# A change to a kernel

A Trainium2 kernel in raw Bass. Each change is traced through the code before it is run; then its result is given, and at the end why.

## The inputs

From the reference program:

~~~python
D_MODEL = 1024
BATCH = 1
SEQ = 512
DEPTH = 1
DEC_BATCH = 8
DEC_SEQ = 8
PAST_LEN = 2048
PAGE_SIZE = 128
N_HEADS = 8
N_KV = 2
HPG = N_HEADS // N_KV
HEAD_DIM = 64
ATTN_WIDTH = N_HEADS * HEAD_DIM
POOL_WIDTH = D_MODEL - ATTN_WIDTH
POOL_WINDOWS = (2, 4, 8, 16)
N_POOL_GROUPS = len(POOL_WINDOWS)
POOL_GROUP = POOL_WIDTH // N_POOL_GROUPS
POOL_HIST = max(POOL_WINDOWS) - 1
BLK = 64
N_SELECT = 16
WINDOW = 512
CMP_HIDDEN = 2 * HEAD_DIM
D_FF = 4 * D_MODEL
Q_BLOCK = 128
KV_WIDTH = N_KV * 2 * HEAD_DIM
PROJ_WIDTH = ATTN_WIDTH + 3 * KV_WIDTH + 3 * N_HEADS + POOL_WIDTH
SPLITS = (ATTN_WIDTH, ATTN_WIDTH + KV_WIDTH, ATTN_WIDTH + 2 * KV_WIDTH,
          ATTN_WIDTH + 3 * KV_WIDTH, ATTN_WIDTH + 3 * KV_WIDTH + 3 * N_HEADS)
BLOCKS_PER_PAGE = PAGE_SIZE // BLK
SCALE = HEAD_DIM ** -0.5
FORCE_SCORE = float(HPG + 1)
NORM_EPS = 1e-6
NEG = -1e30
kernel_name = "hymba_nsa_poolformer_decoder_step"
_drawn_inputs = setup_inputs
def setup_inputs(seed: int = 0) -> dict:
    key = jax.random.key(seed)
    ks = jax.random.split(key, 20)
    n_pages = PAST_LEN // PAGE_SIZE
    n_used = DEC_BATCH * n_pages
    n_pool = n_used + n_used // 4
    wk = min(WINDOW, PAST_LEN)
    nrm = lambda k, shape, scale=1.0: scale * jax.random.normal(k, shape, jnp.float32)
    page_table = jax.random.permutation(ks[0], n_pool)[:n_used].reshape(DEC_BATCH, n_pages).astype(jnp.int32)
    return {
        "x_prompt": nrm(ks[1], (BATCH, SEQ, D_MODEL)),
        "x_sample": nrm(ks[2], (DEC_BATCH, DEC_SEQ, D_MODEL)),
        "cache_cmp": nrm(ks[3], (DEPTH, n_pool, PAGE_SIZE, N_KV, 2, HEAD_DIM)),
        "cache_slc": nrm(ks[4], (DEPTH, n_pool, PAGE_SIZE, N_KV, 2, HEAD_DIM)),
        "state_win": nrm(ks[5], (DEPTH, DEC_BATCH, wk, N_KV, 2, HEAD_DIM)),
        "state_pool": nrm(ks[6], (DEPTH, DEC_BATCH, POOL_HIST, POOL_WIDTH)),
        "page_table": page_table,
        "g_attn": 1.0 + nrm(ks[7], (DEPTH, D_MODEL), 0.05),
        "w_in": nrm(ks[8], (DEPTH, D_MODEL, PROJ_WIDTH), D_MODEL ** -0.5),
        "cmp_pe": nrm(ks[9], (DEPTH, BLK, 2, HEAD_DIM), 0.1),
        "cmp_w1": nrm(ks[10], (DEPTH, 2, BLK, HEAD_DIM, CMP_HIDDEN), (BLK * HEAD_DIM) ** -0.5),
        "cmp_w2": nrm(ks[11], (DEPTH, 2, CMP_HIDDEN, HEAD_DIM), (2.0 / CMP_HIDDEN) ** 0.5),
        "w_pool": nrm(ks[12], (DEPTH, N_POOL_GROUPS, POOL_GROUP, POOL_GROUP), POOL_GROUP ** -0.5),
        "pool_scale": 1.0 + nrm(ks[13], (DEPTH, POOL_WIDTH), 0.1),
        "w_out": nrm(ks[14], (DEPTH, D_MODEL, D_MODEL), D_MODEL ** -0.5),
        "g_mlp": 1.0 + nrm(ks[15], (DEPTH, D_MODEL), 0.05),
        "w_up": nrm(ks[16], (DEPTH, D_MODEL, D_FF), D_MODEL ** -0.5),
        "w_down": nrm(ks[17], (DEPTH, D_FF, D_MODEL), D_FF ** -0.5),
        "g_final": 1.0 + nrm(ks[18], (D_MODEL,), 0.05),
    }
def setup_inputs(seed=0):
    import zlib
    import numpy as np
    out = dict(_drawn_inputs(seed))
    spreads = {}
    factors = {}
    for name, (base, spread) in spreads.items():
        noise = np.random.default_rng([zlib.crc32(name.encode()), seed]).standard_normal(out[name].shape)
        drawn = base * np.exp(spread * noise) if base else spread * noise
        out[name] = __import__('jax').numpy.asarray(drawn.astype(out[name].dtype))
    for name, factor in factors.items():
        out[name] = (out[name] * factor).astype(out[name].dtype)
    return out
~~~

## The kernel

This version passes the check below. Parts that the changes do not touch are left out, as marked.

~~~python
from contextlib import ExitStack
import concourse.bass as bass
from concourse import mybir
import numpy as np
ALU = mybir.AluOpType
ACT = mybir.ActivationFunctionType
AX = mybir.AxisListType
F32 = mybir.dt.float32
F32R = mybir.dt.float32r
BF16 = mybir.dt.bfloat16
I32 = mybir.dt.int32
U32 = mybir.dt.uint32
P = 128
D = 1024
KT_D = D // P
SEQ = 512
# ... lines 17 to 19 left out
TOK = SEQ + NS
HALF = TOK // 2
PTILES = SEQ // P
# ... lines 23 to 26 left out
HD = 64
NKV = 2
HPG = 4
NH = NKV * HPG
KV = NKV * 2 * HD
BLK = 64
NBLK = PAST // BLK
PBLK = SEQ // BLK
# ... lines 35 to 42 left out
UEXT = HIST + SEQ
# ... lines 44 to 46 left out
SCALE = HD ** -0.5
EPS = 1e-6
NEG = -1e30
# ... lines 50 to 52 left out
CHUNK_L = 8
CHUNKS = BLK // CHUNK_L
RING = 4
CHUNKF = CHUNK_L * KV
QUAD = 4
SLOTF = 5 * QUAD * KV
# ... lines 59 to 70 stand in the diff
    t["cmpm"] = (dist >= 0).astype(float).reshape(P, -1)
    t["slopes"] = np.broadcast_to(2.0 ** -(np.arange(NH) + 1.0), (P, NH))
    t["corr"] = np.stack([np.broadcast_to(w / np.minimum(w, np.arange(16) + 1.0), (P, 16)) for w in POOLW],
                         1).reshape(P, -1)
    t["spread8"] = (p[:, None] == np.arange(64)[None] % 8).astype(float)
    t["hmask"] = (p[:, None] // 8 == np.arange(NH)[None]).astype(float)
    t["page4"] = (p[:, None] // 32 == np.arange(4)[None]).astype(float)
    t["page64"] = (p[:, None] // 2 == np.arange(64)[None]).astype(float)
    t["stack17"] = (p[:, None] % 32 == np.arange(17)[None]).astype(float)
    t["quad"] = (p % 32)[:, None].astype(float)
    t["chunk"] = ((p % 2) * CHUNKS)[:, None] + np.arange(CHUNKS)[None] * 1.0
    seq, g, h, tt = p // 64, (p // 32) % 2, (p // 8) % 4, p % 8
    head = g * HPG + h
    slope = 2.0 ** -(head + 1.0)
    end = 64 * (np.arange(NBLK) + 1) - 1
    t["s_cmp"] = -slope[:, None] * (PAST + tt[:, None] - end[None])
    same = (seq[:, None] == seq[None]) & (g[:, None] == g[None]) & (tt[:, None] == tt[None])
    t["headsum"] = same.astype(float)
    t["headrow"] = (head[:, None] == np.arange(NH)[None]).astype(float)
    tok = np.arange(NS)
    pair = np.arange(NB_SEQ // 2)
    d = tt[:, None, None] - (tok % 8)[None, None]
    ok = ((2 * pair[None, :, None] + seq[:, None, None]) == (tok // 8)[None, None]) & (d >= 0)
    t["s_new"] = np.where(ok, -slope[:, None, None] * d, NEG).reshape(P, -1)
    sel = np.zeros((P, len(pair), P))
    for a in pair:
        sel[(2 * a + seq) * 8 + tt, a, p] = 1.0
    t["tokrow"] = sel.reshape(P, -1)
    small = {k: np.ascontiguousarray(v, dtype=np.float32) for k, v in t.items()}
    big = {}
    pos = (np.arange(4)[:, None, None] * 512 + 4 * p[None, None, :] + np.arange(4)[None, :, None]).reshape(-1)
    big["s_slc"] = -slope[:, None] * (PAST + tt[:, None] - pos[None])
    r = (4 * p[None, :] + np.arange(4)[:, None]).reshape(-1)
    dw = WINDOW + tt[:, None] - r[None]
    big["s_win"] = np.where((dw >= 0) & (dw < WINDOW), -slope[:, None] * dw, NEG)
    i = np.arange(NBLK)
    big["before"] = np.broadcast_to((i[None, :] < i[:, None]).astype(float).reshape(1, -1), (P, NBLK * NBLK))
    big = {k: np.ascontiguousarray(v, dtype=np.float32) for k, v in big.items()}
    return small, big
def columns(t):
    at, out = 0, {}
# ... lines 112 to 117 left out
def view(v, *shape):
    if len(shape) == 1:
        return v
    names = "abcd"[:len(shape)]
    return v.rearrange(f"p ({' '.join(names)}) -> p {' '.join(names)}", **dict(zip(names, shape)))
LOW = KT_D * (ROWW + HPG * P)
# ... lines 124 to 129 left out
    at, out = start, {}
# ... lines 131 to 134 left out
def addresses():
    small, _ = tables()
    cw = columns(small)[1]
    core, low = stack(0, (("consts", cw), ("hT", KT_D * TOK), ("mixT", KT_D * TOK), ("small", 160), ("cols", 20),
                          ("zeros", 320), ("ones", P)))
    attention, zone = stack(low + LOW, (("rowsT", TILES * ROWW), ("qT", HPG * TOK), ("kT", 2 * TOK),
                                        ("kcT", NB_SEQ * NBLK + PBLK), ("vcw", (NB_SEQ + 1) * P), ("w2", 2 * HD),
                                        ("peT", BLK), ("gates", TILES * 24), ("grow", 12), ("tab", NB_SEQ * PAGES),
# ... lines 143 to 145 left out
    def sb(name, at, shape, dt=F32):
        return nc.alloc_sbuf_tensor_at(name, shape, dt, offset=SBUF0 + 4 * at)
    return sb
def place(nc, ctx, m):
    sb, a = placer(nc), addresses()
    small, _ = tables()
    m.ccols, cw = columns(small)
    m.consts = sb("consts", a["consts"], [P, cw])
    m.hT = sb("hT", a["hT"], [P, KT_D, TOK])
    m.mixT = sb("mixT", a["mixT"], [P, KT_D, TOK])
    m.small = sb("small", a["small"], [P, 160])
    m.cols = sb("cols", a["cols"], [P, 20])
    m.zeros = sb("zeros", a["zeros"], [1, 640], BF16)
    m.ones = sb("ones", a["ones"], [P, P])
    m.low = sb("low", a["low"], [P, LOW])
# ... lines 161 to 167 stand in the diff
    m.x = sb("px", zone, [P, TILES, D])
    m.xh = sb("pxh", zone + 5120, [P, KT_D, TOK], F32R)
    m.xl = sb("pxl", a["mixT"], [P, KT_D, TOK], F32R)
    m.rows_h = [sb("rows_ah", low, [P, KT_D, RA], F32R), sb("rows_bh", low + 6144, [P, KT_D, RB], F32R)]
    m.rows_l = [sb("rows_al", low + 3072, [P, KT_D, RA], F32R), sb("rows_bl", zone + 9728, [P, KT_D, RB], F32R)]
    m.rows_raw = [sb("rows_araw", zone + 12992, [P, KT_D, RA]), sb("rows_braw", zone + 16064, [P, KT_D, RB])]
# ... lines 174 to 185 left out
    m.rb = sb("prb", a["kT"], [P, TOK])
    m.tf = sb("tab_f", a["kT"] + TOK, [P, P])
    m.t2 = sb("tab_g", a["kT"] + TOK + P, [P, P])
    m.colrows = sb("colrows", a["kT"] + TOK + 2 * P, [20, P])
    m.diag = sb("diag", a["qT"], [P, TILES, P])
def place_attention(nc, m):
# ... lines 192 to 195 left out
    m.qT = sb("qT", a["qT"], [P, HPG, TOK])
    m.kT = sb("kT", a["kT"], [P, 2, TOK])
# ... lines 198 to 201 left out
    m.w2 = sb("w2", a["w2"], [P, 2, HD])
    m.peT = sb("peT", a["peT"], [P, BLK])
    m.gates = sb("gates", a["gates"], [P, TILES, 24])
# ... lines 205 to 209 left out
    def at(a, *shape):
        n = int(np.prod(shape))
        return view(m.low[:, a:a + n] if a < LOW else m.zone[:, a - LOW:a - LOW + n], *shape)
# ... lines 213 to 222 left out
    m.w1l = [sb(f"w1l{s}", z + WORK - LOW + 2048 * s + 1024, [P, CHUNK_L, HID], F32R) for s in range(2)]
    m.pe_in = at(WORK + 10240, P)
    m.hx = at(LOW + 1088, 2, 2, NB_SEQ * NBLK + PBLK)
    m.ht = at(LOW, 2, 2, NB_SEQ * NBLK + PBLK)
    m.slot = [at(SLOTF * s + (s // 2) * (LOW - 2 * SLOTF), 5, QUAD, KV) for s in range(4)]
# ... lines 228 to 234 stand in the diff
    m.spT = [at(w + 1536 + 512 * s, 512) for s in range(3)]
    m.spX = at(w + 3072, 384)
    m.big = at(w + 3456, bw)
    m.qs = at(w + 7040, NB_SEQ * HD)
    m.imp, m.selb = at(w + 7552, 32), at(w + 7584, 32)
    m.o_sb = at(w + 7616, P)
    m.sp = [at(w + 7744, 2720), m.rowsT[:, 0:4, :].rearrange("p a b -> p (a b)")[:, 0:2720]]
    m.skT = [m.kT[:, s, 0:SEQ] for s in range(2)] + m.spT[0:2]
    m.gt, m.eq = (m.qT[:, 2 * s:2 * s + 2, 0:SEQ].rearrange("p c (a b) -> p c a b", b=NBLK) for s in range(2))
def place_mlp(nc, m):
    sb, a = placer(nc), addresses()
    at, _ = stack(a["low"] + LOW, (("xh", KT_D * TOK), ("xl", KT_D * TOK), ("wh", 4 * KT_D * P), ("wl", 4 * KT_D * P),
                                   ("ah", KT_D * TOK), ("al", KT_D * TOK), ("tmp", 4 * TOK), ("norm", 2 * TOK)))
# ... lines 248 to 256 left out
def const(m, name):
    a, n = m.ccols[name]
    return m.consts[:, a:a + n]
def bigconst(m, name):
    a, n = m.bcols[name]
    return m.big[:, a:a + n]
def keys(m, i, br, n=P):
# ... lines 264 to 271 stand in the diff
    eng.indirect_dma_start(m.slot[2 * (n % 2) + e][:, x, :, :].rearrange("p q c -> p (q c)"), None, cache,
                           bass.IndirectOffsetOnAxis(ap=m.idx_slc[:, at:at + 1], axis=0))\
       .then_inc(sems.slc_in[n % 2][x], 16)
def load_window(eng, m, s, b, sems):
    eng.dma_start(m.slot[s][:, 4, :, :].rearrange("p q c -> p (q c)"),
                  m.state_win[0, b].rearrange("(p q) g c d -> p (q g c d)", q=QUAD)).then_inc(sems.win_in[s // 2], 16)
def project(nc, m, sems, sem):
    pb = m.pb
    ident = const(m, "ident")
# ... lines 281 to 301 left out
    ss, rstd = m.small[:, 0:TILES], m.small[:, 8:8 + TILES]
    var = m.small[:, 16:16 + TILES]
    ga, psc = m.cols[:, 0:8], m.cols[:, 16:20]
    pgc = m.small[:, 56:58]
    pgs = m.small[:, 64:96]
    first = lambda i: 0 if i < PTILES else NS
    NU = 8
    def raw_unit(u):
        if u < 4:
            return m.u_raw[:, :, PG * u:PG * u + PG]
        return m.q_raw.rearrange("p k (g j d) -> p k j g d", g=NKV, j=HPG)[:, :, u - 4]
    def slot_unit(slots, u):
        v = slots[u % 4][:, :, :]
        return v if u < 4 else v.rearrange("p k (g d) -> p k g d", g=NKV)
    def half(v, hf):
        return v[:, HALF * hf:HALF * hf + HALF]
    def on_sync(sp):
# ... lines 319 to 332 left out
        sp.dma_start(m.tab[:, :], m.page_table.rearrange("(o b) n -> o (b n)", o=1).broadcast_to([P, P]))\
# ... lines 334 to 355 left out
        cgd = lambda v: v.rearrange("p (c g d) -> p g c d", c=2, g=NKV)
        for i in range(PTILES):
            for br, po in ((1, m.o_pslc), (2, m.o_pwin)):
                for g in range(NKV):
                    sp.dma_start(po[0, 0, P * i:P * i + P, g], cgd(m.rowsT[:, i, KV * br:KV * br + KV])[:, g])\
                      .then_inc(states_out, 16)
        for g in range(NKV):
# ... lines 363 to 373 left out
    def on_gpsimd(pool):
        pool.memset(m.zeros[:, :], 0.0).then_inc(sems.cleared, 1)
        pool.memset(m.ones[:, :], 1.0).then_inc(sems.cleared, 1)
# ... lines 377 to 460 left out
    def on_vector(dve):
# ... lines 462 to 501 left out
        def mix(gi, steps):
# ... lines 503 to 515 left out
            dve.tensor_tensor(src[:, HIST:HIST + 16], src[:, HIST:HIST + 16],
                              const(m, "corr")[:, 16 * gi:16 * gi + 16], ALU.mult).then_inc(pool_step, 1)
# ... lines 518 to 549 left out
        dve.tensor_scalar(var, ss, 1.0 / D, EPS, ALU.mult, ALU.add).then_inc(norm_step, 1)
        dve.wait_ge(norm_step, STD)
        dve.reciprocal(rstd, rstd).then_inc(norm_step, 1)
# ... lines 553 to 564 left out
        dve.tensor_tensor(t2.rearrange("p (a k) -> p a k", k=4), tf.rearrange("p (a k) -> p a k", k=4),
                          const(m, "page4").unsqueeze(1).broadcast_to([P, 32, 4]), ALU.mult).then_inc(idx_step, 1)
        dve.wait_ge(idx_step, 2)
        dve.tensor_reduce(pgs, t2.rearrange("p (a k) -> p a k", k=4), AX.X, ALU.add).then_inc(idx_step, 1)
        dve.wait_ge(idx_step, 3)
        dve.tensor_scalar(m.idx_slc[:, :], pgs, 32.0, const(m, "quad"), ALU.mult, ALU.add).then_inc(idx_step, 1)
        dve.tensor_tensor(t2.rearrange("p (a k) -> p a k", k=64), tf.rearrange("p (a k) -> p a k", k=64),
                          const(m, "page64").unsqueeze(1).broadcast_to([P, 2, 64]), ALU.mult).then_inc(idx_step, 1)
        dve.wait_ge(idx_step, 5)
        dve.tensor_reduce(pgc, t2.rearrange("p (a k) -> p a k", k=64), AX.X, ALU.add).then_inc(idx_step, 1)
        dve.wait_ge(idx_step, 6)
        dve.scalar_tensor_tensor(out=m.idx_cmp[:, :, :], in0=pgc.unsqueeze(2).broadcast_to([P, 2, CHUNKS]),
                                 scalar=2.0 * CHUNKS,
                                 in1=const(m, "chunk").unsqueeze(1).broadcast_to([P, 2, CHUNKS]),
                                 op0=ALU.mult, op1=ALU.add).then_inc(idx_step, 1)
        dve.wait_ge(rb_step, RB_SUMMED)
        dve.tensor_copy(m.rb[:, 0:SEQ], pb[0][:, :])
        dve.tensor_copy(m.rb[:, SEQ:TOK], pb[1][:, 0:NS]).then_inc(rb_step, 1)
# ... lines 583 to 612 left out
        dve.tensor_scalar(m.gates[:, 0:PTILES, :], m.gates[:, 0:PTILES, :], 1.0, None, ALU.add).then_inc(gate_step, 1)
# ... lines 614 to 617 left out
        dve.reciprocal(m.gates[0:NS, PTILES, :], m.gates[0:NS, PTILES, :]).then_inc(gate_step, 1)
# ... lines 619 to 712 left out
def load_chunk(eng, m, sems, ck):
# ... lines 714 to 718 left out
def load_w1(eng, m, sems, ck):
# ... lines 720 to 723 left out
def compress(nc, m, sems, sem):
    pb = m.pb
# ... lines 726 to 759 left out
    def on_scalar(act):
# ... lines 761 to 770 left out
        for br in range(2):
            act.wait_ge(kt_turned, br + 1)
            act.activation(m.kT[:, br, 0:SEQ], pb[5 + br][:, :], ACT.Copy, scale=-1.0).then_inc(kt_kept, 1)
# ... lines 774 to 812 left out
    def on_vector(dve):
# ... lines 814 to 832 left out
        for c in range(2):
# ... lines 834 to 836 left out
            dve.scalar_tensor_tensor(out=m.ht[:, c], in0=m.ht[:, c], scalar=1 / GELU_K, in1=m.hx[:, c],
                                     op0=ALU.add, op1=ALU.mult).then_inc(gelu, 1)
        for c in range(2):
            dve.wait_ge(gtanh, c + 1)
            dve.scalar_tensor_tensor(out=m.hx[:, c], in0=m.ht[:, c], scalar=1.0, in1=m.hx[:, c], op0=ALU.add,
# ... lines 842 to 851 left out
    def on_tensor(pe):
# ... lines 853 to 870 left out
        for c in range(2):
            pe.matmul(pb[2 + c][:, 0:P], m.zeros[0:1, 0:P], m.zeros[0:1, P:2 * P], start=True, stop=True)
        def turn(u):
# ... lines 874 to 883 left out
            for q in range(2):
                for hg in range(4):
                    at = KV * (2 * (u % CU) + q) + P * (hg % 2)
                    for r in range(2):
                        half = slice(64 * r, 64 * r + 64)
# ... lines 889 to 892 left out
        def hidden(u):
            ck = u // CU
            half = [slice(HD * c, HD * c + HD) for c in range(2)]
# ... lines 896 to 909 left out
        def hidden_prompt(ck):
            for a in range(CHUNK_L):
                l, j = CHUNK_L * ck + a, a % 4
                for c in range(2):
                    half = slice(HD * c, HD * c + HD)
                    last = pe.matmul(pb[2 + c][32 * j:32 * j + 17, 0:P], m.blkp[half, l, :],
                                     m.w1[ck % 2][half, a, :], start=False, stop=False, skip_group_check=True,
                                     tile_position=(HD * c, 32 * j))
# ... lines 918 to 920 left out
        for u in range(UNITS + 1):
# ... lines 922 to 927 left out
            if u == UNITS - 1:
                pe.wait_ge(phid, PSUM_KEPT)
                for c in range(2):
                    last = pe.matmul(pb[3][:, 256 + 17 * c:273 + 17 * c], m.p16[c], const(m, "stack17"),
# ... lines 932 to 935 left out
        for g in range(2):
            last = pe.matmul(pb[0][HD * g:HD * g + HD, 0:NBT + PBLK], m.w2[:, 0, :], m.hx[:, 0, g, :],
# ... lines 938 to 940 left out
        for b in range(NB_SEQ + 1):
            n = NBLK if b < NB_SEQ else PBLK
            for g in range(2):
                last = pe.matmul(pb[1 + b // 4][0:n, P * (b % 4) + HD * g:P * (b % 4) + HD * g + HD],
                                 m.hx[:, 1, g, NBLK * b:NBLK * b + n], m.w2[:, 1, :], start=True, stop=True)
            if b in (3, 7, 8):
                last.then_inc(kc_mm, 1)
    return on_sync, on_gpsimd, on_scalar, on_vector, on_tensor
# ... lines 949 to 955 stand in the diff
    kc_ready, c_scored, c_step, c_exp, c_ready, c_turned, ct_ready = (
        sem("kc_ready"), sem("c_scored"), sem("c_step"), sem("c_exp"), sem("c_ready"),
        sem("c_turned"), sem("ct_ready"))
    U = 2 * PTILES
    AHEAD = 4
    tile = lambda v: PTILES - 1 - (v % U) // 2
    width = lambda v: P * (tile(v) + 1)
    branch = lambda v: v % 2
    nm = lambda v: m.small[:, 2 * (v % 4):2 * (v % 4) + 2]
    su = lambda v: m.small[:, 8 + 2 * (v % 4):8 + 2 * (v % 4) + 2]
    cst, csum = m.small[:, 32:64], m.small[:, 64:96]
    heads = [P, PTILES, NH, PBLK]
    cc4 = m.cc.rearrange("p (i h n) -> p i h n", i=PTILES, h=NH)
    KC0 = NB_SEQ * NBLK
    def per_head(v):
        return v.rearrange("p (i h) -> p i h", h=NH)
    with nc.Block() as block:
        @block.sync
        def _(sp):
            for b in range(4):
                load_window(sp, m, b, b, sems)
        @block.gpsimd
        def _(pool):
            pool.memset(m.kc2, 0.0).then_inc(sems.cleared, 1)
# ... lines 980 to 988 stand in the diff
        @block.scalar
# ... lines 990 to 997 stand in the diff
                act.wait_ge(p_turned, j * U + (v + 1))
                act.activation(m.cpT[v % 2][:, 1, 0:width(v)], pb[5][:, 0:width(v)], ACT.Copy).then_inc(kept_act, 1)
            def body(j, last):
                for u in range(U):
                    if not last or u + 1 < U:
                        keep_turned(j, u + 1)
                    if u == U - 1:
                        act.wait_ge(o_done, j + 1)
                        act.activation(m.mixT[:, j, 0:SEQ], pb[6][:, :],
                                       ACT.Copy).then_inc(o_kept, 1)
                    if not last or u + AHEAD < U:
                        exponent(j, u + AHEAD)
            exponent(0, 0)
            act.wait_ge(c_step, 3)
            act.activation(m.cc, m.cc, ACT.Exp).then_inc(c_exp, 1)
            act.wait_ge(c_scored, 2)
            act.activation(m.vrep[0:64, :], pb[6][0:64, 0:P], ACT.Copy).then_inc(ct_ready, 1)
            exponent(0, 1)
            for v in range(2, AHEAD):
                exponent(0, v)
            keep_turned(0, 0)
            for j in range(HPG):
# ... lines 1020 to 1051 stand in the diff
            def body(j, last):
                for u in range(U):
                    if not last or u + 1 < U:
                        keep_turned(j, u + 1)
                    if not last or u + AHEAD < U:
# ... lines 1057 to 1064 stand in the diff
                last = dve.tensor_copy(m.kc2[a:a + HD, PBLK * g:PBLK * g + PBLK], m.kcT[a:a + HD, KC0:KC0 + PBLK])
            last.then_inc(kc_ready, 1)
# ... lines 1067 to 1073 stand in the diff
            for g in range(2):
                c = cc4[:, :, HPG * g:HPG * g + HPG, :]
                last = dve.tensor_tensor(c, c, pb[7][:, 0:256].rearrange("p (i j g n) -> p g i j n", i=PTILES, j=HPG,
                                                                         g=2)[:, g], ALU.add)
            last.then_inc(c_step, 1)
            dve.wait_ge(c_step, 1)
            dve.tensor_reduce(per_head(cst), cc4, AX.X, ALU.max).then_inc(c_step, 1)
            dve.wait_ge(c_step, 2)
            dve.tensor_tensor(cc4, cc4, per_head(cst).unsqueeze(3).broadcast_to(heads), ALU.subtract)\
# ... lines 1083 to 1085 left out
            dve.tensor_tensor(cc4, cc4, const(m, "cmpm").rearrange("p (i n) -> p i n", n=PBLK).unsqueeze(2)
                              .broadcast_to(heads), ALU.mult).then_inc(c_step, 1)
            dve.wait_ge(c_step, 4)
            dve.tensor_reduce(per_head(csum), cc4, AX.X, ALU.add).then_inc(c_step, 1)
# ... lines 1090 to 1093 left out
            dve.reciprocal(csum, csum).then_inc(c_step, 1)
            sums(0, 2)
            dve.wait_ge(c_step, 7)
            dve.tensor_tensor(per_head(csum), per_head(csum), m.gates[:, 0:PTILES, 0:NH], ALU.mult)\
# ... lines 1098 to 1100 left out
            dve.tensor_tensor(cc4, cc4, per_head(csum).unsqueeze(3).broadcast_to(heads), ALU.mult)\
# ... lines 1102 to 1108 left out
            heads_first = [64, HPG, NKV, HD]
            dve.tensor_tensor(m.vst[0:64].rearrange("p j (g d) -> p j g d", g=NKV),
                              m.vrep[0:64, :].rearrange("p (g d) -> p g d", g=NKV).unsqueeze(1).broadcast_to(heads_first),
                              const(m, "hmask")[0:64, :].rearrange("p (g j) -> p j g", g=NKV).unsqueeze(3)
                              .broadcast_to(heads_first), ALU.mult).then_inc(vst_staged, 1)
            for j in range(HPG):
                body(j, j == HPG - 1)
        @block.tensor
# ... lines 1117 to 1128 stand in the diff
                if v >= 1:
                    pe.wait_ge(kept_dve, j * U + v)
                    pe.wait_ge(kept_act, j * U + v)
                n = tile(v) + 1
                for g in range(2):
                    for k in range(n):
                        to = 64 * (n * g + k)
                        for h in range(2):
                            half = slice(64 * h, 64 * h + 64)
                            last = pe.transpose(pb[4 + h][:, to:to + 64], m.cp[v % 4][half, g, P * k:P * k + P],
                                                ident[half, half])
                last.then_inc(p_turned, 1)
            def values(j, u):
                i, br = tile(u), branch(u)
                pe.wait_ge(kept_dve, j * U + (u + 1))
                pe.wait_ge(kept_act, j * U + (u + 1))
                if u == 0:
                    if j:
                        pe.wait_ge(o_kept, j)
                out = lambda g: pb[6][HD * g:HD * g + HD, P * i:P * i + P]
                for k in range(i + 1):
                    for g in range(2):
                        last = pe.matmul(out(g), values_at(m, k, br)[:, HD * g:HD * g + HD],
                                         m.cpT[u % 2][:, :, 64 * ((i + 1) * g + k):64 * ((i + 1) * g + k) + 64],
                                         start=(br == 0 and k == 0), stop=False,
                                         skip_group_check=True)
                if br == 1:
                    for g in range(2):
                        last = pe.matmul(out(g), m.vst[0:64, j, HD * g:HD * g + HD], m.ccT[0:64, P * i:P * i + P],
                                         start=False, stop=True, skip_group_check=True)
                if u == U - 1:
# ... lines 1160 to 1168 stand in the diff
            scores(0, 1)
            pe.wait_ge(kc_ready, 1)
            for i in range(PTILES):
                for j in range(HPG):
                    a = 64 * i + 16 * j
                    last = pe.matmul(pb[7][:, a:a + 16], m.qT[:, j, P * i:P * i + P], m.kc2, start=True, stop=True)
            last.then_inc(c_scored, 1)
            pe.matmul(pb[6][0:64, 0:P], const(m, "spread8")[0:PBLK, :], m.vc[0:PBLK, NB_SEQ, :], start=True, stop=True)\
              .then_inc(c_scored, 1)
            for v in range(2, AHEAD):
# ... lines 1179 to 1184 left out
            pe.wait_ge(vst_staged, 1)
            for j in range(HPG):
                body(j, j == HPG - 1)
def sample(nc, m, sems, sem):
    pb = m.pb
    ident = const(m, "ident")
# ... lines 1191 to 1196 left out
    c_step, c_exp, p_cmp, imp_mm, sel_step, selb_ready, pre_ready = (
        sem("sc_step"), sem("sc_exp"), sem("p_cmp"), sem("imp_mm"), sem("sel_step"), sem("selb_ready"),
        sem("s_pre_ready"))
    rank, win_summed, summed, mx_ready, exped = sem("rank"), sem("win_summed"), sem("s_summed"), sem("mx_ready"), sem("s_exped")
    p_turned, pt_act, pt_dve, v_done = sem("s_p_turned"), sem("pt_act"), sem("pt_dve"), sem("v_done")
    f_step, o_step, merged, o_turned, o_kept = (
        sem("f_step"), sem("o_step"), sem("merged"), sem("so_turned"), sem("so_kept"))
    sm = m.small
# ... lines 1205 to 1211 left out
    ORDER = (0, 4, 1, 2, 3)
    X = len(ORDER)
    UN = 2 * X
    VN = X + 1
# ... lines 1216 to 1218 left out
    def pack(eng, n, u):
        x, e = ORDER[u // 2], u % 2
        if e == 0 or PACKER[u - 1] != PACKER[u]:
            if x < 4:
                eng.wait_ge(sems.slc_in[n % 2][x], 32 * (n // 2 + 1))
            else:
                eng.wait_ge(sems.win_in[n % 2], 32 * (n // 2 + 1))
        if UN * n + u >= 3:
            eng.wait_ge(k_turned, UN * n + u - 2)
        dst = m.kst[(UN * n + u) % 3].rearrange("p (a d) -> p a d", d=HD)
        src = m.slot[2 * (n % 2) + e][:, x].rearrange("p q (g k) -> p (q g) k", g=NKV)[:, :, 0:HD]
        if PACKER[u] == "act":
            eng.activation(dst, src, ACT.Copy).then_inc(packed["act"], 1)
        else:
            eng.tensor_copy(dst, src).then_inc(packed[PACKER[u]], 1)
    def count_packed(n, u):
        return n * PACKER.count(PACKER[u]) + PACKER[:u + 1].count(PACKER[u])
    with nc.Block() as block:
        @block.sync
        def _(sp):
# ... lines 1239 to 1243 left out
            sp.wait_ge(v_done, VN * (NPAIR - 2) + X)
# ... lines 1245 to 1247 left out
        def _(pool):
            pool.memset(m.qs, 0.0).then_inc(sems.cleared, 1)
            for n in range(NPAIR):
# ... lines 1251 to 1255 left out
                if n >= 2:
                    pool.wait_ge(p_turned, VN * (n - 1))
                for x in range(4):
                    pool.tensor_tensor(
                        m.sp[n % 2][:, 512 * x:512 * x + 512].rearrange("p (m b q) -> p m b q", m=4, b=8),
                        bigconst(m, "s_slc")[:, 512 * x:512 * x + 512].rearrange("p (m b q) -> p m b q", m=4, b=8),
                        m.selb[:, 8 * x:8 * x + 8].unsqueeze(1).unsqueeze(3).broadcast_to([P, 4, 8, 16]),
                        ALU.add).then_inc(pre_ready, 1)
# ... lines 1264 to 1270 left out
        def _(act):
# ... lines 1272 to 1276 left out
            def keep_output(n):
                act.wait_ge(o_turned, n + 1)
                for g in range(2):
                    a = HD * g
                    last = act.activation(
                        m.mixT[a:a + HD, 0:HPG, SEQ + 2 * DEC * n:SEQ + 2 * DEC * (n + 1)]
                        .rearrange("p h (e t) -> p e h t", e=2),
                        pb[5][a:a + HD, OT:OT + P].rearrange("p (e g h t) -> p e g h t", e=2, g=2, h=HPG)[:, :, g],
                        ACT.Copy)
                last.then_inc(o_kept, 1)
            def exponents(n):
                act.wait_ge(mx_ready, n + 1)
                act.activation(m.sp[n % 2][:, 0:NSL], m.sp[n % 2][:, 0:NSL], ACT.Exp, bias=nmx(n)[:, 0:1],
                               accum_out=ssum(n)[:, 0:1])
                act.activation(m.sp[n % 2][:, WIN0:CMP0], m.sp[n % 2][:, WIN0:CMP0], ACT.Exp, bias=nmx(n)[:, 1:2],
                               accum_out=ssum(n)[:, 1:2]).then_inc(exped, 1)
            for n in range(NPAIR + 1):
# ... lines 1294 to 1307 left out
                if n >= 1:
                    for i in range(3):
                        act.wait_ge(p_turned, VN * (n - 1) + i + 1)
# ... lines 1311 to 1323 left out
        def _(dve):
# ... lines 1325 to 1336 left out
            dve.tensor_reduce(m.grow[:, :], gt12, AX.X, ALU.add).then_inc(g_step, 1)
# ... lines 1338 to 1349 left out
            def compressed(n):
                cmpp = m.sp[n % 2][:, CMP0:CMP0 + NBLK]
                dve.wait_ge(c_exp, n + 1)
                dve.reciprocal(csum, csum).then_inc(c_step, 1)
                dve.wait_ge(c_step, n * C_STEPS + 3)
                dve.tensor_scalar(cmpp, cmpp, csum, None, ALU.mult).then_inc(p_cmp, 1)
            def select(n):
# ... lines 1357 to 1371 left out
                dve.tensor_tensor(m.eq, m.eq, bigconst(m, "before").rearrange("p (c a b) -> p c a b", c=2, b=NBLK),
                                  ALU.mult).then_inc(sel_step, 1)
                dve.wait_ge(sel_step, n * SEL_STEPS + 4)
                dve.tensor_tensor(m.gt, m.gt, m.eq, ALU.add).then_inc(sel_step, 1)
                dve.wait_ge(sel_step, n * SEL_STEPS + 5)
                if n:
                    dve.wait_ge(pre_ready, 4 * n)
# ... lines 1379 to 1381 left out
                dve.tensor_scalar(m.selb, m.selb, N_SELECT - 1.5, NEG, ALU.is_ge, ALU.mult).then_inc(selb_ready, 1)
            def merge(n):
                dve.wait_ge(exped, n + 1)
                dve.reciprocal(ssum(n), ssum(n)).then_inc(f_step, 1)
# ... lines 1386 to 1397 left out
            for n in range(NPAIR + 1):
                if n < NPAIR:
# ... lines 1400 to 1404 left out
                    dve.wait_ge(scored, X * n + 2)
                    dve.tensor_tensor_reduce(m.sp[n % 2][:, WIN0:WIN0 + WINDOW], bigconst(m, "s_win"), pb[4][:, :],
                                             1.0, -3e38, ALU.add, ALU.max, mx(n)[:, 5:6]).then_inc(win_summed, 1)
                    for x in range(4):
                        dve.wait_ge(pre_ready, n * 4 + x + 1)
                        dve.wait_ge(scored, X * n + ORDER.index(x) + 1)
                        a = 512 * x
                        dve.tensor_tensor_reduce(m.sp[n % 2][:, a:a + 512], m.sp[n % 2][:, a:a + 512], pb[x][:, :],
                                                 1.0, -3e38, ALU.add, ALU.max, mx(n)[:, x:x + 1]).then_inc(summed, 1)
# ... lines 1414 to 1416 left out
                    dve.tensor_reduce(nmx(n)[:, 1:2], mx(n)[:, 5:7], AX.X, ALU.max, negate=True).then_inc(mx_ready, 1)
                if n >= 1:
                    for i in range(3, VN):
                        dve.wait_ge(p_turned, VN * (n - 1) + i + 1)
# ... lines 1421 to 1429 left out
        def _(pe):
# ... lines 1431 to 1480 left out
            def turn_probs(n, i):
                if i == 0:
                    pe.wait_ge(exped, n + 1)
# ... lines 1484 to 1497 left out
                last.then_inc(p_turned, 1)
            def values(n, i):
                if i < 3:
                    pe.wait_ge(pt_act, 3 * n + i + 1)
                else:
                    pe.wait_ge(pt_dve, 3 * n + i - 2)
                if i == 0:
                    pe.wait_ge(win_summed, min(n + 2, NPAIR))
                    if n:
                        pe.wait_ge(merged, n)
                out = lambda e, r: pb[4][64 * e:64 * e + 64, P * r:P * r + P]
                for mm in range(QUAD if i < X else 0):
                    for e in range(2):
                        last = pe.matmul(out(e, int(ORDER[i] == 4)).rearrange("p (g d) -> p g d", g=NKV),
                                         m.spT[i % 3][:, P * mm + 64 * e:P * mm + 64 * e + 64],
                                         m.slot[2 * (n % 2) + e][:, ORDER[i], mm, :]
                                         .rearrange("p (g k) -> p g k", g=NKV)[:, :, HD:2 * HD],
                                         start=(i == 0 and mm == 0), stop=False, skip_group_check=True)
                if i == X:
                    for e in range(2):
                        pe.matmul(out(e, 2), m.spX[0:NBLK, 2 * P + 64 * e:2 * P + 64 * e + 64], m.vc[:, 2 * n + e, :],
                                  start=False, stop=False, skip_group_check=True)
                        for br in range(2):
                            last = pe.matmul(out(e, br), m.spX[0:NS, P * br + 64 * e:P * br + 64 * e + 64],
                                             values_at(m, PTILES, br, NS), start=False, stop=(br == 1),
                                             skip_group_check=True)
                last.then_inc(v_done, 1)
# ... lines 1525 to 1549 left out
def load_w_out(eng, m, sems, s):
    dst = m.raw_w[s]
    src = m.w_out[0][:, 512 * s:512 * s + 512]
    for g in range(2):
        eng.dma_start(dst[HD * g:HD * g + HD, 0:HPG, :],
                      src[256 * g:256 * g + 256, :].rearrange("(j d) n -> d j n", d=HD)).then_inc(sems.ring_in[s], 16)
    eng.dma_start(dst[:, HPG:KT_D, :], src[512:D, :].rearrange("(k p) n -> p k n", p=P)).then_inc(sems.ring_in[s], 16)
def mlp(nc, m, sems, sem):
    pb = m.pb
# ... lines 1559 to 1581 left out
    with nc.Block() as block:
        @block.sync
        def _(sp):
            sp.dma_start(m.gfin, m.g_final.rearrange("(o d) -> o d", o=1).broadcast_to([P, D])).then_inc(gf_in, 16)
# ... lines 1586 to 1604 left out
        def _(pool):
            for n in range(1, KT_D - 1):
# ... lines 1607 to 1609 left out
                pool.tensor_tensor(sqsum, sqsum, m.sq[n % 2], ALU.add).then_inc(sq_added, 1)
            for n in range(1, KT_D - 1):
# ... lines 1612 to 1614 left out
                pool.tensor_tensor(sqsum, sqsum, m.sq[n % 2], ALU.add).then_inc(sq_added, 1)
# ... lines 1616 to 1672 left out
        def _(dve):
# ... lines 1674 to 1699 left out
            dve.reciprocal(m.rb, m.rb).then_inc(rb_ready, 1)
# ... lines 1701 to 1735 left out
            dve.tensor_scalar(yv, pb[0][:, 0:TILES], 1.0 / D, EPS, ALU.mult, ALU.add).then_inc(y_norm, 1)
            dve.wait_ge(y_norm, Y_STD)
            dve.reciprocal(yv, yv).then_inc(y_norm, 1)
# ... lines 1739 to 1822 left out
def build(nc, m):
    with ExitStack() as ctx:
        place(nc, ctx, m)
        def sem(name):
            return ctx.enter_context(nc.semaphore(name))
# ... lines 1828 to 1883 left out
~~~

## The check

Each version is built for the chip and then run in the instruction-level simulator with its race detector on. The run must end, and the outputs must be finite and agree with the reference within bounds. A version can fail by a data race, a semaphore race, a deadlock, NaN or inf, wrong values, a read of memory that it has not written, or a refusal by the build. The simulator fills memory that was never written with NaN and refuses most reads of bytes that still belong to an earlier tile. The race detector takes semaphore waits and drains, with what follows from them, as order. Queue order serves between TensorE's matmuls and transposes, except in the row-tile case below; on another engine it does not order a compute instruction's write after an earlier compute instruction's read, whatever the distance. It also counts as data races, when nothing orders them, two engines on one PSUM bank and 32-partition quadrant, reads included; two matmuls from different row tiles of one tiling mode into one bank and quadrant; and two Pool instructions in which different Q7 cores both read or both write the same 16 partitions, the cores being counted from each operand's start partition. A wait on an engine's compute instruction covers its earlier compute instructions. Most reads of SBUF or PSUM bytes last written under another tensor's name are refused, padding included.

## Change 1, to the kernel above

~~~diff
--- before.py
+++ after.py
@@ -59,12 +59,23 @@
 GELU_C, GELU_K = 0.7978845608028654, 0.044715
 def rows(i):
     return P if i < PTILES else NS
+def halves(v):
+    bits = (np.ascontiguousarray(v, dtype=np.float32).view(np.uint32) >> 16).astype(np.uint16)
+    return bits.view(np.float32)
 def tables():
     t = {}
     p = np.arange(P)
     t["ident"] = np.eye(P)
-    x = np.arange(SEQ)[None, :] - (SEQ - P)
-    t["negd"] = np.where(x <= p[:, None], x - p[:, None], NEG)
+    x = np.arange(SEQ) - (SEQ - P)
+    left, right = np.zeros((P, HPG, P)), np.zeros((P, SEQ))
+    for g in range(NKV):
+        slope = 2.0 ** -(HPG * g + np.arange(HPG) + 1.0)
+        left[64 * g] = slope[:, None] * p[None]
+        left[64 * g + 1:64 * g + 3] = -slope[None, :, None]
+        right[64 * g:64 * g + 3] = np.ones(SEQ), x % P, x - x % P
+    future = [np.where(p[None] > p[:, None] % 64 + 64 * h, -NEG, 0.0) for h in range(2)]
+    pick = [(p[None] == p[:, None] % 64 + 64 * h).astype(float) for h in range(2)]
+    t["pen"] = halves(np.concatenate([left.reshape(P, -1), right] + future + pick, axis=1))
     q = np.arange(SEQ).reshape(PTILES, P).T[:, :, None]
     dist = q - (64 * (np.arange(PBLK)[None, None, :] + 1) - 1)
     t["cmpd"] = np.where(dist >= 0, -dist, NEG).reshape(P, -1)
@@ -161,7 +172,12 @@
     m.raw_w = [view(m.low[:, 4096 * s:4096 * s + 4096], KT_D, 512) for s in range(2)]
     m.gfin = m.low[:, 8192:8192 + D]
     m.sq = [m.low[:, 9216 + TOK * s:9216 + TOK * (s + 1)] for s in range(2)]
-    m.pb = [ctx.enter_context(nc.psum_tensor(f"bank{i}", [P, 512], F32)) for i in range(8)]
+    m.banks = ctx.enter_context(nc.psum_tensor("banks", [P, 8, 512], F32))
+    m.pb = [m.banks[:, i, :] for i in range(8)]
+    pen = const(m, "pen").bitcast(BF16)
+    m.pen_q = view(pen[:, 0:HPG * P], HPG, P)
+    m.pen_k = pen[:, 512:1024]
+    m.future, m.pick = view(pen[:, 1024:1280], 2, P), view(pen[:, 1280:1536], 2, P)
 def place_project(nc, m):
     sb, a = placer(nc), addresses()
     low, zone = a["low"], a["zone"]
@@ -228,7 +244,6 @@
     w = WORK
     m.cp = [at(w + 1024 * s, 2, 512) for s in range(4)]
     m.cpT = [at(w + 4096 + 1024 * s, 2, 512) for s in range(2)]
-    m.pre = at(w + 6144, 2, 512)
     m.vst, m.ccT, m.cc = at(w + 7168, HPG, P), at(w + 7680, 512), at(w + 8192, 256)
     m.vrep, m.kc2 = at(w + 8448, P), at(w + 8704, 16)
     m.kst = [at(w + 512 * s, 512) for s in range(3)]
@@ -264,8 +279,6 @@
     return m.rowsT[0:n, i, KV * (br + 1):KV * (br + 1) + P]
 def values_at(m, i, br, n=P):
     return m.rowsT[0:n, i, KV * (br + 1) + P:KV * (br + 2)]
-def hold(eng, m, k):
-    eng.memset(m.small[:, 150 + k:151 + k], 0.0)
 def load_pages(eng, m, n, e, x, sems):
     cache = m.cache_slc.rearrange("l n (r q) g c d -> (l n r) (q g c d)", q=QUAD)
     at = (2 * n + e) * 4 + x
@@ -949,7 +962,7 @@
 def prompt(nc, m, sems, sem):
     pb = m.pb
     ident = const(m, "ident")
-    pre_ready, vst_staged, rec = sem("pre_ready"), sem("vst_staged"), sem("rec")
+    vst_staged = sem("vst_staged")
     scored, smax, exped, scl_ready = sem("scored"), sem("smax"), sem("exped"), sem("scl_ready")
     scaled, p_turned, kept_act, kept_dve = sem("scaled"), sem("p_turned"), sem("kept_act"), sem("kept_dve")
     o_done, o_kept = sem("o_done"), sem("o_kept")
@@ -980,9 +993,12 @@
             loads = [(n, e, x) for n in range(2) for x in range(4) for e in range(2)]
             for t in range(HPG * U):
                 pool.wait_ge(scl_ready, t + 1)
-                v = t % U
-                pool.tensor_tensor(m.cp[v % 4][:, :, 0:width(v)], m.cp[v % 4][:, :, 0:width(v)],
-                                   su(v).unsqueeze(2).broadcast_to([P, 2, width(v)]), ALU.mult).then_inc(scaled, 1)
+                j, v = t // U, t % U
+                for g in range(2):
+                    a = NH * (1 + branch(v)) + HPG * g + j
+                    last = pool.tensor_scalar(m.cp[v % 4][:, g, 0:width(v)], m.cp[v % 4][:, g, 0:width(v)],
+                                              su(v)[:, g:g + 1], m.gates[:, tile(v), a:a + 1], ALU.mult, ALU.mult)
+                last.then_inc(scaled, 1)
                 if 1 <= t <= len(loads):
                     n, e, x = loads[t - 1]
                     load_pages(pool, m, n, e, x, sems)
@@ -990,8 +1006,10 @@
         def _(act):
             def exponent(j, v):
                 act.wait_ge(smax, j * U + (v + 1))
+                if j * U + v >= 4:
+                    act.wait_ge(p_turned, j * U + (v - 3))
                 for g in range(2):
-                    last = act.activation(m.cp[v % 4][:, g, 0:width(v)], m.cp[v % 4][:, g, 0:width(v)], ACT.Exp,
+                    last = act.activation(m.cp[v % 4][:, g, 0:width(v)], pb[2 * (v % 2) + g][:, 0:width(v)], ACT.Exp,
                                           bias=nm(v)[:, g:g + 1], scale=-1.0, accum_out=su(v)[:, g:g + 1])
                 last.then_inc(exped, 1)
             def keep_turned(j, v):
@@ -1020,32 +1038,13 @@
                 body(j, j == HPG - 1)
         @block.vector
         def _(dve):
-            def stage_penalties(j):
-                for g in range(2):
-                    last = dve.tensor_scalar(m.pre[:, g, :], const(m, "negd"),
-                                             const(m, "slopes")[:, j + HPG * g:j + HPG * g + 1], -1.0, ALU.mult,
-                                             ALU.mult)
-                last.then_inc(pre_ready, 1)
             def sums(j, v):
-                w = width(v)
-                if v % U == 0:
-                    dve.wait_ge(pre_ready, j + (v // U + 1))
                 dve.wait_ge(scored, j * U + (v + 1))
-                if v >= 4:
-                    dve.wait_ge(p_turned, j * U + (v - 3))
-                hold(dve, m, v % U)
-                for g in range(2):
-                    last = dve.tensor_tensor_reduce(m.cp[v % 4][:, g, 0:w], m.pre[:, g, SEQ - w:SEQ],
-                                                    pb[2 * (v % 2) + g][:, 0:w], 1.0, 3e38, ALU.add, ALU.min,
-                                                    nm(v)[:, g:g + 1])
-                last.then_inc(smax, 1)
+                dve.tensor_reduce(nm(v), m.banks[:, 2 * (v % 2):2 * (v % 2) + 2, 0:width(v)], AX.X, ALU.min)\
+                   .then_inc(smax, 1)
             def factors(j, v):
                 dve.wait_ge(exped, j * U + (v + 1))
-                a = NH * (1 + branch(v))
-                gt = m.gates[:, tile(v), a:a + NH].rearrange("p (g h) -> p g h", g=2)[:, :, j + v // U]
-                dve.reciprocal(su(v), su(v)).then_inc(rec, 1)
-                dve.wait_ge(rec, j * U + (v + 1))
-                dve.tensor_tensor(su(v), su(v), gt, ALU.mult).then_inc(scl_ready, 1)
+                dve.reciprocal(su(v), su(v)).then_inc(scl_ready, 1)
             def keep_turned(j, v):
                 dve.wait_ge(p_turned, j * U + (v + 1))
                 dve.tensor_copy(m.cpT[v % 2][:, 0, 0:width(v)], pb[4][:, 0:width(v)]).then_inc(kept_dve, 1)
@@ -1057,8 +1056,6 @@
                         sums(j, u + AHEAD)
                     if not last or u + AHEAD - 1 < U:
                         factors(j, u + AHEAD - 1)
-                    if not last and u == AHEAD - 1:
-                        stage_penalties(j + 1)
             dve.wait_ge(sems.cleared, 3)
             for g in range(2):
                 a = HD * g
@@ -1067,7 +1064,6 @@
             dve.tensor_tensor(cc4, const(m, "cmpd").rearrange("p (i n) -> p i n", n=PBLK).unsqueeze(2)
                               .broadcast_to(heads), const(m, "slopes").unsqueeze(1).unsqueeze(3).broadcast_to(heads),
                               ALU.mult).then_inc(c_ready, 1)
-            stage_penalties(0)
             sums(0, 0)
             dve.wait_ge(c_ready, 1)
             dve.wait_ge(c_scored, 1)
@@ -1117,12 +1113,20 @@
         def _(pe):
             def scores(j, v):
                 i, w = tile(v), width(v)
-                if v >= 2:
-                    pe.wait_ge(smax, j * U + (v - 1))
+                bank = lambda g: pb[2 * (v % 2) + g]
+                side = [slice(HD * g, HD * g + HD) for g in range(2)]
+                if j * U + v >= 2:
+                    pe.wait_ge(exped, j * U + (v - 1))
                 for g in range(2):
-                    a = HD * g
-                    last = pe.matmul(pb[2 * (v % 2) + g][:, 0:w], m.qT[a:a + HD, j + v // U, P * i:P * i + P],
-                                     m.kT[a:a + HD, branch(v), 0:w], start=True, stop=True)
+                    pe.matmul(bank(g)[:, 0:w], m.pen_q[side[g], (j + v // U), :], m.pen_k[side[g], SEQ - w:SEQ],
+                              start=True, stop=False)
+                for h in range(2):
+                    for g in range(2):
+                        pe.matmul(bank(g)[:, w - P:w], m.pick[side[g], h, :], m.future[side[g], h, :], start=False,
+                                  stop=False)
+                for g in range(2):
+                    last = pe.matmul(bank(g)[:, 0:w], m.qT[side[g], (j + v // U), P * i:P * i + P],
+                                     m.kT[side[g], branch(v), 0:w], start=False, stop=True)
                 last.then_inc(scored, 1)
             def turn(j, v):
                 pe.wait_ge(scaled, j * U + (v + 1))
@@ -1160,9 +1164,9 @@
                     last.then_inc(o_done, 1)
             def body(j, last):
                 for u in range(U):
-                    values(j, u)
                     if not last or u + 1 < U:
                         turn(j, u + 1)
+                    values(j, u)
                     if not last or u + AHEAD < U:
                         scores(j, u + AHEAD)
             scores(0, 0)
~~~

### Trace

1. Hunks in order.
   - Tables: `halves` is added, and const `negd` (512 columns) becomes `pen` (1536 bf16 packed in 768 fp32 columns).
   - Place: eight PSUM tensors become one `m.banks` [128, 8, 512] with `m.pb[i]` as views. `pen` is bitcast into `pen_q`, `pen_k`, `future`, `pick`.
   - Attention: `m.pre` and `hold` are removed.
   - Prompt semaphores: `pre_ready` and `rec` are removed.
   - Pool: a two-scalar `tensor_scalar` per g uses `su` and `gates`.
   - ACT: exp reads PSUM banks 0-3 and writes `cp`, with a new `p_turned` wait.
   - DVE: `sums` is one `tensor_reduce` over two banks, and `factors` is only the reciprocal.
   - PE: `scores` does four accumulating matmuls per bank and waits on `exped`. `body` issues `turn(u+1)` before `values(u)`.

2. Is the packing right? `concatenate` gives 512+512+2·128+2·128 = 1536 columns. The top 16 bits become uint16, and `.view(np.float32)` gives [128, 768]. Bitcast slices 0:512, 512:1024, 1024:1280 and 1280:1536 match that order, with element 0 in the low half both ways. Are the values exact in bf16? p ≤ 127 needs 7 bits and is scaled by a power of two. x % 128 ≤ 127, and x − x%128 is one of −384, −256, −128, 0. All survive truncation. 1e30 is truncated slightly, which is harmless. No fp32 word is a NaN pattern, since the high halves are ordinary bf16 values.

3. Does the product equal the old penalty? The old one was −slope·(x−p) = slope·(p−x), added to q·(−k). The new one, for side g, has rows 64g to 64g+2: slope·p·1 − slope·(x%P) − slope·(x−x%P) = slope·(p−x). The other rows are zero and are loaded as part of `consts`. Column SEQ−w+n is x = n−128i, so p−x = 128i+p−n, the distance. Slope index HPG·g+j agrees with the old `j + HPG * g`.
   Mask: out[m, n] = Σ pick[k,h,m]·future[k,h,n]. Only k%64 = m%64 with h = m//64 contributes, giving 1e30 where n > m, in columns w−128 to w. That is the diagonal block, and the earlier blocks hold no future key. The minimum and `scale=-1.0, bias=nm` still give exp(min − s). Values agree.

4. Accumulation flags. The first matmul, `start=True` on `[:, 0:w]` with M=128, clears the bank's bits over all four quadrants and sets them on columns 0..w−1. The `pick` matmuls with `start=False` therefore add, and so does the final q·k. The two groups open at once lie in banks 2(v%2) and 2(v%2)+1, so neither clears the other. The PSUM page's warning about two groups in one bank does not apply.
   Row tiles: side g=0 is rows 0-63 and g=1 is rows 64-127. Each bank receives only one of them, for every v, so two row tiles never share a bank here. bf16 and fp32 operands are paired alike within each matmul, and the output is fp32. How the group bookkeeping treats a narrower middle matmul is not printed; bank-wise it sits inside the open group.

5. Bank reuse. `scores(v)` waits `exped` ≥ jU+v−1, meaning tile v−2 has been exponentiated. For v=2 the wait is 1; for v=3 it is 2; for j=1, v=4 it is 11, which is tile 10 of the flat order, two before 12. ACT's exp waited `smax` of that tile, so the DVE reduce of the bank also finished. While ACT reads pair v%2, PE writes only the other pair. DVE and ACT on the same pair are ordered by `smax`. For tiles 0 and 1, the banks belong to an earlier phase. Closed by `pe.wait_ge(exped, j * U + (v - 1))`.

6. `cp` and the statistics. ACT now writes `cp[v%4]` after `p_turned` ≥ jU+v−3: tile v−4 is transposed, and that turn waited for `scaled`, which followed the Pool reads of `su` and `gates`. So the overwrites of both `cp` and `su` are ordered. For tile 4 the wait is 1; for j=3, v=7 it is 28. `nm(v)` is overwritten by `sums(v+4)`, which waits `scored`; that score waited for `exped` of tile v+2, later than ACT's read for tile v. Ordered. `reciprocal(su)` waits `exped`, and Pool waits `scl_ready`. Dropping `rec` drops a single-writer chain whose second instruction is gone too.

7. Pool operands. `su(v)[:, g:g+1]` and `gates[:, tile, a:a+1]` are both fp32 [128,1] in SBUF. a = NH(1+br)+4g+j reproduces the old (g h) index at j. Gates are finished in an earlier phase. All operands start at partition 0, so the core mapping is one to one, and the two g halves touch different bytes. `scaled` rises once per tile, on the second.

8. DVE reduce: input [128, 2, w] fp32 across two banks, one PSUM input, output [128, 2] in SBUF. The Trainium skill's advanced page says one instruction may read several PSUM banks. Legal.

9. Order swap. Does `cpT` lose protection? `keep_turned(u+1)` writes `cpT[(u+1)%2]`, last read by `values(u−1)`. PE issues turn(u), values(u−1), scores(u+3), turn(u+1), so `p_turned` for u+1 still comes after values(u−1). The TensorE page states that matmuls complete in program order. The transposes' banks 4 and 5 are guarded by `kept_dve` and `kept_act` ≥ jU+v. Bank 6 at j>0: `values(j,0)` still waits `o_kept`. At the end of j, ACT waits `p_turned` jU+9, which PE issues before values(7), then `o_done`. That order is satisfiable.

10. Deadlock in the prologue? PE: scores 0, 1, the compressed scores, then 2 (needs exp 0) and 3 (needs exp 1). ACT's exp 1 sits behind `c_step` 3 and `c_scored` 2, both issued before scores 3 by PE and before `sums(0, 2)` on DVE. `sums(0, 1)` is in left-out lines, and it must precede `sums(0, 2)` for the `smax` count to work.
    Steady trip u=2: turn(3) needs factors(3), in DVE trip 0, which needs exp 3. scores(6) needs exp 4, in ACT trip 0. ACT trip 0 needs `smax` 5, from scores(4) at the end of PE trip 0. Every edge points to an earlier trip. Last trip, j=3, u=7: no turn, exp or scores, only values. No cycle.

11. Space: `consts` grows by 256 columns, 1024 bytes. The printed tables sum to 2134 columns, so core is about 2134+4608+4608+160+20+320+128 = 11978 words. With RA=384 and RB=408 (from the row buffers' spacing), ROWW is 792 and LOW is 10432. The MLP stack adds 4608+4608+4096+4096+4608+4608+2304+1152 = 30080. Total about 52490 words or about 209,960 bytes, against about 208 KiB usable, so about 2,850 are left after the MLP stack. The attention zone cannot be totalled from printed lines, but the printed part comes out similarly. Unseen additions remain possible, though the printed sum fits.

12. Names: do other readers of `negd`, `m.pre` or `hold` exist? None is printed after the change. The left-out lines are not judged. Using `pb[i]` as a view works with every printed slice and rearrange. One PSUM tensor name also avoids cross-name reads.

13. Weighing: no fault was found. The riskiest new access is ACT reading score banks late while PE refills them, closed by `pe.wait_ge(exped, j * U + (v - 1))`. Next is ACT's write to `cp`, closed by its `p_turned` wait. Remaining doubt lies in the narrow margin of SBUF and the group check. The forecast is a pass.

Verdict before the run: it passes the check (chance of passing: 82 in 100).

### Result

The version passed the check. It also gave the right result on a Trainium2 chip.

## Why change 1 passed

A near version failed with a data race:

~~~text
PsumBankConflict: PSUM bank conflict (core 0): PE WRITE(banks) and the earlier PE WRITE(banks) both use PSUM bank 0, partitions 0-31, and nothing orders them: the earlier instruction is PE instruction #1764 and engine PE is only synchronized with PE instructions through #1761. PSUM collision: two Tensor Engine matmuls from different row tiles (stationary operands at SBUF partitions 0 and 64, tiling mode 64x128) write the same PSUM bank quadrant (partitions 0-127 and 0-127) without ordering. The PE array runs different row tiles of one tiling mode concurrently; on trn2 this is NRT error 1004 (PSUM_COLLISION) at 4 or more fp32 columns per matmul and silently wrong sums at 1-2 columns.
[cut]
~~~

From that version to this one:

~~~diff
--- before.py
+++ after.py
@@ -74,6 +74,7 @@
         left[64 * g + 1:64 * g + 3] = -slope[None, :, None]
         right[64 * g:64 * g + 3] = np.ones(SEQ), x % P, x - x % P
-    future = np.where(p[None] > p[:, None], -NEG, 0.0)
-    t["pen"] = halves(np.concatenate([left.reshape(P, -1), right, future, np.eye(P)], axis=1))
+    future = [np.where(p[None] > p[:, None] % 64 + 64 * h, -NEG, 0.0) for h in range(2)]
+    pick = [(p[None] == p[:, None] % 64 + 64 * h).astype(float) for h in range(2)]
+    t["pen"] = halves(np.concatenate([left.reshape(P, -1), right] + future + pick, axis=1))
     q = np.arange(SEQ).reshape(PTILES, P).T[:, :, None]
     dist = q - (64 * (np.arange(PBLK)[None, None, :] + 1) - 1)
@@ -176,5 +177,6 @@
     pen = const(m, "pen").bitcast(BF16)
     m.pen_q = view(pen[:, 0:HPG * P], HPG, P)
-    m.pen_k, m.future, m.ident16 = pen[:, 512:1024], pen[:, 1024:1152], pen[:, 1152:1280]
+    m.pen_k = pen[:, 512:1024]
+    m.future, m.pick = view(pen[:, 1024:1280], 2, P), view(pen[:, 1280:1536], 2, P)
 def place_project(nc, m):
     sb, a = placer(nc), addresses()
@@ -1119,7 +1121,8 @@
                     pe.matmul(bank(g)[:, 0:w], m.pen_q[side[g], (j + v // U), :], m.pen_k[side[g], SEQ - w:SEQ],
                               start=True, stop=False)
-                for g, r in ((0, 0), (1, 1), (0, 1), (1, 0)):
-                    pe.matmul(bank(g)[:, w - P:w], m.ident16[side[r], :], m.future[side[r], :], start=False,
-                              stop=False)
+                for h in range(2):
+                    for g in range(2):
+                        pe.matmul(bank(g)[:, w - P:w], m.pick[side[g], h, :], m.future[side[g], h, :], start=False,
+                                  stop=False)
                 for g in range(2):
                     last = pe.matmul(bank(g)[:, 0:w], m.qT[side[g], (j + v // U), P * i:P * i + P],
~~~

The riskiest place is the causal mask inside an open accumulation group. A 64-row tile can place only 64 distinct rows of a 128-row mask at once, so each bank needs two mask matmuls, and their row tile matters.

The near version looped `for g, r in ((0, 0), (1, 1), (0, 1), (1, 0))` with `m.ident16[side[r], :]`. Bank 0 was written from partitions 0-63, then from 64-127. The message reports this: stationary operands at partitions 0 and 64, tiling mode 64x128, bank 0, the earlier write being PE instruction #1764 while PE is synchronized with PE instructions only through #1761. The message does not print the lines, so the pair is likely a matmul of row tile 0 into `bank(0)` and the (0, 1) mask matmul.

Here the stationary operand is `m.pick[side[g], h, :]` and the moving one `m.future[side[g], h, :]`. `p[:, None] % 64 + 64 * h` lets either side's 64 rows serve both output halves, so all four matmuls into a bank use the same row tile. The rule comes from the message and the PSUM page: different row tiles of one tiling mode may not access one bank and quadrant at once, and TensorE queue order is not enough there. Between tiles, `pe.wait_ge(exped, j * U + (v - 1))` holds back reuse of a bank.

The trace in hindsight. The forecast was right. Step 4 decided it: "Each bank receives only one of them, for every v, so two row tiles never share a bank here", which is exactly what the near version broke. This sentence is false: "Every edge points to an earlier trip" in step 10. `keep_turned(j, u + 1)` on ACT and DVE waits for `turn(j, u + 1)` of the same PE trip, and `sums(j, u + AHEAD)` waits for `scores(j, u + AHEAD)` of the same trip. Those same-trip edges run only from PE to DVE and ACT and from DVE to ACT, and each wait of PE points to an earlier trip, so the conclusion of no cycle stands. Recounted: 2134 constant columns, about 52490 words, about 209,960 bytes, about 2,850 left after the MLP stack; the `exped` wait of 11 at j=1, v=4; the `p_turned` wait of 28 at j=3, v=7. Step 10 rested on left-out lines for `sums(0, 1)`, step 11 for the attention zone and for widths inferred from buffer spacing, and step 12 for other readers of removed names. The pass settles those doubts, and that the narrower middle matmuls are accepted in an open group.

To carry over. When matmuls with fewer than 128 contraction rows are added to an accumulation group, list the start partition of every stationary operand that writes each PSUM bank. Those of one tiling mode that write the same quadrant should lie in one row tile unless a wait or an explicit drain orders the switch.
